# A change to a kernel

A Trainium2 kernel in raw Bass. Each change is traced through the code before it is run; then its result is given, and at the end why.

## The inputs

From the reference program:

~~~python
D_MODEL = 1024
BATCH = 1
SEQ = 512
DEPTH = 2
CHUNK = 64
Q_BLOCK = 128
EPS = 1e-6
MLA_HEADS = 8
QK_NOPE_DIM = 64
QK_ROPE_DIM = 32
V_HEAD_DIM = 64
Q_LORA_RANK = 768
KV_LORA_RANK = 256
ROPE_THETA = 10000.0
MLA_WIDTH = MLA_HEADS * V_HEAD_DIM
SSD_HEADS = 8
SSD_HEAD_DIM = 64
SSD_INNER = SSD_HEADS * SSD_HEAD_DIM
SSD_GROUPS = 2
SSD_STATE = 128
CONV_WIDTH = 4
CONV_DIM = SSD_INNER + 2 * SSD_GROUPS * SSD_STATE
MIX_WIDTH = MLA_WIDTH + SSD_INNER
D_FF = 4 * D_MODEL
IN_PROJ_DIM = Q_LORA_RANK + KV_LORA_RANK + QK_ROPE_DIM + SSD_INNER + CONV_DIM + SSD_HEADS
kernel_name = "hymba_mla_ssd_sandwich_trunk"
_drawn_inputs = setup_inputs
def setup_inputs(seed: int = 0) -> dict:
    key = jax.random.key(seed)
    ks = jax.random.split(key, 24)
    f32 = jnp.float32
    def normal(k, shape, scale):
        return jax.random.normal(k, shape, f32) * scale
    def gain(k, shape):
        return 1.0 + 0.02 * jax.random.normal(k, shape, f32)
    x = jax.random.normal(ks[0], (BATCH, SEQ, D_MODEL), f32)
    offset = jax.random.randint(ks[1], (BATCH, 1), 0, 4096, dtype=jnp.int32)
    positions = (offset + jnp.arange(SEQ, dtype=jnp.int32)[None, :]).astype(jnp.int32)
    dt0 = jnp.exp(jax.random.uniform(ks[2], (DEPTH, SSD_HEADS), f32)
                  * (math.log(0.1) - math.log(0.001)) + math.log(0.001))
    dt_bias = dt0 + jnp.log(-jnp.expm1(-dt0))
    a_log = jnp.log(jax.random.uniform(ks[3], (DEPTH, SSD_HEADS), f32, minval=1.0, maxval=16.0))
    return {
        "x": x,
        "positions": positions,
        "pre_mix_norm": gain(ks[4], (DEPTH, D_MODEL)),
        "w_in": normal(ks[5], (DEPTH, D_MODEL, IN_PROJ_DIM), D_MODEL ** -0.5),
        "q_norm": gain(ks[6], (DEPTH, Q_LORA_RANK)),
        "w_uq": normal(ks[7], (DEPTH, Q_LORA_RANK, MLA_HEADS * (QK_NOPE_DIM + QK_ROPE_DIM)), Q_LORA_RANK ** -0.5),
        "kv_norm": gain(ks[8], (DEPTH, KV_LORA_RANK)),
        "w_ukv": normal(ks[9], (DEPTH, KV_LORA_RANK, MLA_HEADS * (QK_NOPE_DIM + V_HEAD_DIM)), KV_LORA_RANK ** -0.5),
        "conv_w": normal(ks[10], (DEPTH, CONV_WIDTH, CONV_DIM), CONV_WIDTH ** -0.5),
        "conv_b": normal(ks[11], (DEPTH, CONV_DIM), 0.01),
        "dt_bias": dt_bias,
        "a_log": a_log,
        "d_skip": gain(ks[12], (DEPTH, SSD_HEADS)),
        "ssd_norm": gain(ks[13], (DEPTH, SSD_INNER)),
        "w_out": normal(ks[14], (DEPTH, MIX_WIDTH, D_MODEL), MIX_WIDTH ** -0.5),
        "post_mix_norm": gain(ks[15], (DEPTH, D_MODEL)),
        "pre_mlp_norm": gain(ks[16], (DEPTH, D_MODEL)),
        "w_up": normal(ks[17], (DEPTH, D_MODEL, D_FF), D_MODEL ** -0.5),
        "w_down": normal(ks[18], (DEPTH, D_FF, D_MODEL), D_FF ** -0.5),
        "post_mlp_norm": gain(ks[19], (DEPTH, D_MODEL)),
    }
def setup_inputs(seed=0):
    import zlib
    import numpy as np
    out = dict(_drawn_inputs(seed))
    spreads = {}
    factors = {'q_norm': 8.0,
     'kv_norm': 8.0,
     'conv_b': 3.862,
     'd_skip': 5.304,
     'ssd_norm': 2.941,
     'post_mix_norm': 2.701,
     'pre_mlp_norm': 3.117,
     'post_mlp_norm': 3.547}
    for name, (base, spread) in spreads.items():
        noise = np.random.default_rng([zlib.crc32(name.encode()), seed]).standard_normal(out[name].shape)
        drawn = base * np.exp(spread * noise) if base else spread * noise
        out[name] = __import__('jax').numpy.asarray(drawn.astype(out[name].dtype))
    for name, factor in factors.items():
        out[name] = (out[name] * factor).astype(out[name].dtype)
    return out
~~~

## The kernel

This version passes the check below. Parts that the changes do not touch are left out, as marked.

~~~python
from contextlib import ExitStack
import numpy as np
import concourse.bass as bass
from concourse import mybir
F32 = mybir.dt.float32
F32R = mybir.dt.float32r
BF16 = mybir.dt.bfloat16
I32 = mybir.dt.int32
ACT = mybir.ActivationFunctionType
ALU = mybir.AluOpType
AX = mybir.AxisListType.X
P = 128
EPS = 1e-6
NEG = -1e30
D_MODEL, SEQ, DEPTH = 1024, 512, 2
HEADS, NOPE, ROPE, VDIM = 8, 64, 32, 64
QK = NOPE + ROPE
Q_RANK, KV_RANK = 768, 256
S_HEADS, GROUPS, STATE, TAPS = 8, 2, 128, 4
INNER = S_HEADS * 64
# ... lines 21 to 23 left out
TT = SEQ // P
KD = D_MODEL // P
HG = S_HEADS // GROUPS
SCALE = float(QK) ** -0.5
C_KV = Q_RANK
C_KR = C_KV + KV_RANK
C_Z = C_KR + ROPE
C_XBC = C_Z + INNER
# ... lines 32 to 38 left out
N_UQ = N_IN
N_UKV = N_UQ + 3
N_OUT = N_UKV + 1
# ... lines 42 to 57 left out
    for _ in range(2):
# ... lines 59 to 63 left out
S_BANK = {3: (0, 0), 2: (1, 0), 0: (1, 384), 1: (2, 0)}
# ... lines 65 to 67 left out
T_BANK = {0: (3, 0), 1: (4, 0), 3: (4, 384), 2: (5, 0)}
T_AT = {0: 0, 1: 512, 3: 896, 2: 1024}
PACKED = 1280
def trunk(nc, A, consts, out):
    ctx = ExitStack()
    with ctx:
# ... lines 74 to 76 left out
        XH = sb("x_hi", [P, KD, SEQ], F32R)
        XL = sb("x_lo", [P, KD, SEQ], F32R)
        RAW = sb("w_raw", [P, RING, 2048])
        WH = sb("w_hi", [P, SPLIT, 2048], F32R)
        WL = sb("w_lo", [P, SPLIT, 2048], F32R)
        COS = sb("cos", [P, SEQ])
        SIN = sb("sin", [P, SEQ])
        POST = sb("post_w", [P, D_MODEL])
        CT = sb("consts", [P, N_CONST])
        VEC = sb("vec_rows", [N_VEC, P])
        VC = sb("vec_cols", [P, N_VEC])
        SCR = sb("scratch", [P, 3, SEQ])
        DTB = sb("dt_bias_b", [P, S_HEADS])
        ALOG = sb("a_log_b", [P, S_HEADS])
# ... lines 91 to 94 left out
        AHL = sb("a_halves", [P, 2, TT * S_HEADS], F32R)
        SQ = sb("squares", [P, SEQ])
        SQA = sb("squares_sum", [P, SEQ])
        SELB = sb("first_chunk", [1, P], BF16)
        MASKB = sb("mask_row", [1, CHUNK], BF16)
        DTT = sb("dt_small", [P, 8, TT * S_HEADS])
        DT, AA, CST = DTT[:, 0, :], DTT[:, 1, :], DTT[:, 2, :]
        CLX = sb("chunk_log", [P, 2, HG, TT])
# ... lines 103 to 106 left out
        def union(*variants):
            got, most = [], 0
            for v in variants:
                with ExitStack() as s:
                    got.append([sb(n, shape, dt, s) for n, shape, dt in v])
                most = max(most, sum(4 * int(np.prod(shape[1:])) for _, shape, _ in v))
            sb(variants[0][0][0] + "_zone", [P, most // 4])
            return got
        SM = sb("krope_dt", [40, SEQ])
        (CQ,), (V, PT0), (UTOK,), (RELU, SQR) = union(
            [("c_rows", [P, 8, SEQ], F32)],
            [("v", [P, TT, HEADS * VDIM], F32), ("p_t0", [P, PACKED], F32)],
# ... lines 119 to 131 stand in the diff
             ("act_lo", [P, 8, SEQ], F32R)],
# ... lines 133 to 135 left out
        PS = ctx.enter_context(nc.psum_tensor("ps", [P, 8, 512], F32))
        ident, tri, ones = CT[:, K_ID:K_ID + P], CT[:, K_TRI:K_TRI + P], CT[:, K_ONE:K_ONE + P]
# ... lines 138 to 150 stand in the diff
            return SIDE.index(item) % 2 if item in SIDE else 1 + (item - 1) % 5
        names = """raw0 raw1 raw2 raw3 params broad pre_w post_mlp hi_done lo_done w_used
# ... lines 153 to 159 left out
        S = {n: ctx.enter_context(nc.semaphore(n)) for n in names}
# ... lines 161 to 163 left out
        with nc.Block() as block:
            @block.sync
            def _(sp):
# ... lines 167 to 174 left out
                def step(ins):
                    n[0] += 1
                    ins.then_inc(boot_v, 1)
                    v.wait_ge(boot_v, n[0])
# ... lines 179 to 228 left out
        with nc.Fori(0, DEPTH) as layer:
            with nc.Block() as block:
# ... lines 231 to 233 left out
                def _(sp):
# ... lines 235 to 248 left out
                    small = w_view(RAW, 0, 0)
# ... lines 250 to 256 stand in the diff
                            for buf, name in ((DTB, "dt_bias"), (ALOG, "a_log"), (DSKB, "d_skip")):
                                sp.dma_start(buf[:, :], at(name).to_broadcast([P, S_HEADS])).then_inc(S["broad"], 16)
                            sp.dma_start(POST[:, :], at("post_mix_norm").to_broadcast([P, D_MODEL])
                                         ).then_inc(S["broad"], 16)
                    for i in range(3):
                        load(N_UQ + i, rows("w_uq", 256 * i, 256 * i + 256, 0, HEADS * QK))
# ... lines 263 to 269 stand in the diff
                            n = N_MLP + i
# ... lines 271 to 282 left out
                N_BROAD = 16 * 4
# ... lines 284 to 287 left out
                def _(pe):
                    def three(dst, w, x, start, stop):
                        for i, (a, b) in enumerate(((w[1], x[0]), (w[0], x[1]), (w[0], x[0]))):
                            last = pe.matmul(dst, a, b, start=start and i == 0, stop=stop and i == 2)
                        return last
# ... lines 293 to 305 left out
                    pe.wait_ge(S["params"], 5 * 16)
# ... lines 307 to 313 stand in the diff
                        wh, wl = held[n]
# ... lines 315 to 321 stand in the diff
                        elif m == 10:
# ... lines 323 to 346 stand in the diff
                        last.then_inc(S["btok"], 1)
                        for c in range(TT):
                            last = pe.matmul(PS[:, 3, P * c:P * c + P], XB[:, 4 + g, P * c:P * c + P],
                                             XB[:, 6 + g, P * c:P * c + P], start=True, stop=True)
                        last.then_inc(S["cb"], 1)
# ... lines 352 to 358 stand in the diff
                                    last = pe.matmul(PS[:, 4 + hh, P * c:P * c + P],
# ... lines 360 to 362 left out
                    def scan_x(g):
# ... lines 364 to 370 left out
                    def scan_states(g):
                        pe.wait_ge(S["bt"], g + 1)
                        pe.wait_ge(S["cbm"], g + 1)
                        for c in range(TT - 1):
                            pe.wait_ge(S["xdd"], 3 * g + c + 1)
                            pe.matmul(PS[:, 2 + c // 2, 256 * (c % 2):256 * (c % 2) + 256], BT[:, c, :], XDD[:, c, :],
                                      start=True, stop=True).then_inc(S["st_mm"], 1)
                    def scan_y(g):
                        pe.wait_ge(S["xd"], 2 * g + 2)
                        pe.wait_ge(S["yexp"], 2 * g + 2)
                        for jj in range(2):
                            for hl in range(2):
                                hh = 2 * jj + hl
# ... lines 384 to 389 left out
                        for jj in range(2):
                            for c in range(1, TT):
                                pe.wait_ge(S["st_ready"], 3 * g + c)
                                last = pe.matmul(PS[:, 4 + jj, P * c:P * c + P], ST[:, c - 1, P * jj:P * jj + P],
# ... lines 394 to 402 stand in the diff
                    pe.wait_ge(S["act_ev"], 1)
# ... lines 404 to 460 stand in the diff
                        if u < 2:
                            pe.wait_ge(S["q_rr"], u + 1)
                        elif u < 6:
                            pe.wait_ge(S["q_ev"], u - 1)
                        else:
                            pe.wait_ge(S["k_ev"], u - 5)
                        for k in range(2):
# ... lines 468 to 477 stand in the diff
                            pe.wait_ge(S["kro"], 1)
# ... lines 479 to 484 stand in the diff
                    pe.wait_ge(S["v_ev"], 4)
                    pe.wait_ge(S["ylo"], 4)
                    def scores(h):
                        for u, unit in enumerate(S_UNITS):
                            if h:
                                pe.wait_ge(S["p_done"], 3 * (h - 1) + u + 1)
                            for i in unit:
                                bank, col = S_BANK[i]
# ... lines 493 to 602 left out
                def _(a):
                    n_steps = [0]
                    def step(ins):
                        n_steps[0] += 1
                        ins.then_inc(S["act_step"], 1)
                        a.wait_ge(S["act_step"], n_steps[0])
# ... lines 609 to 632 left out
                    def rsqrt_wide(i):
                        a.wait_ge(S["rsb_x"], i + 1)
                        step(a.activation(SCR[:, 0, :], SCR[:, 2, :], ACT.Ln))
                        a.activation(SCR[:, 0, :], SCR[:, 0, :], ACT.Exp, scale=-0.5).then_inc(S["rsb_y"], 1)
# ... lines 637 to 651 left out
                    def out_of_bank(m):
# ... lines 653 to 659 left out
                                         scale=VC[:, V_CW + 24 + c:V_CW + 25 + c]).then_inc(S["conv0"], 1)
# ... lines 661 to 667 stand in the diff
                            elif i >= 2:
                                a.wait_ge(S["sq_add"], min(i - 1, 5))
                            a.activation((SQA if i in (0, 6) else SQ)[:, :], src, ACT.Square).then_inc(S["act_ev"], 1)
                    for m in range(9):
                        if m == 0 or m % 2:
                            hi((m + 1) // 2 + 1)
# ... lines 674 to 687 stand in the diff
                        out_of_bank(m)
                    def b_tokens(g):
                        a.wait_ge(S["btok"], g + 1)
                        a.activation(BT[:, :, :], PS[:, 2, :].rearrange("p (c n) -> p c n", c=TT), ACT.Copy
                                     ).then_inc(S["bt"], 1)
                    def decays(g):
                        if g:
                            a.wait_ge(S["y_n"], 2)
                        for jj in range(2):
# ... lines 697 to 701 left out
                            for hh in (2 * jj, 2 * jj + 1):
# ... lines 703 to 709 stand in the diff
                    def y_squares(g):
# ... lines 711 to 777 stand in the diff
# ... lines 778 to 844 left out
                def _(v):
                    n_steps = [0]
                    def step(ins):
                        n_steps[0] += 1
                        ins.then_inc(S["dve_step"], 1)
                        v.wait_ge(S["dve_step"], n_steps[0])
                    def lo(n, q=None):
                        v.wait_ge(S["hi_done"], n + 1 if q is None else q * 8 + n + 1)
                        for (raw, h, l), last in cuts(n):
                            ins = v.tensor_tensor(l, raw, f32(h), ALU.subtract)
                            if last:
                                ins.then_inc(S["lo_done"], 1)
# ... lines 857 to 888 left out
                    def rsqrt_wide(i, src, count):
                        x, y, r = SCR[:, 2, :], SCR[:, 0, :], SCR[:, 1, :]
                        v.tensor_scalar(x, src, 1 / count, EPS, ALU.mult, ALU.add).then_inc(S["rsb_x"], 1)
                        v.wait_ge(S["rsb_y"], i + 1)
                        step(v.tensor_tensor(r, y, y, ALU.mult))
                        step(v.scalar_tensor_tensor(r, r, -0.5, x, ALU.mult, ALU.mult))
                        step(v.scalar_tensor_tensor(r, r, 1.5, y, ALU.add, ALU.mult))
# ... lines 896 to 900 left out
                    for t in range(TT):
# ... lines 902 to 912 stand in the diff
                                ins = v.scalar_tensor_tensor(XB[:, c, s:SEQ], PS[:, in_bank(c + 1), 0:SEQ - s],
# ... lines 914 to 917 left out
                        if n == 1:
# ... lines 919 to 923 left out
# ... lines 924 to 962 stand in the diff
                            chp = lambda w: w.rearrange("p (c h d) -> p c h d", c=2, h=HG)
                            dt4 = th(DT)[:, 2 * i:2 * i + 2, HG * g:HG * g + HG].unsqueeze(3).to_broadcast([P, 2, HG, 64])
                            v.tensor_tensor(XD[:, 2 * i:2 * i + 2, :].rearrange("p c (h d) -> p c h d", h=HG),
                                            chp(PS[:, 4 + i, :]), dt4, ALU.mult).then_inc(S["xd"], 1)
# ... lines 967 to 985 left out
                    def outputs(g):
                        v.wait_ge(S["zs"], g + 1)
                        for jj in range(2):
# ... lines 989 to 996 left out
                            step(v.tensor_tensor(y[:, P:SEQ], y[:, P:SEQ], SCR[:, 0, P:SEQ], ALU.add))
# ... lines 998 to 1004 stand in the diff
                                                   ALU.mult, ALU.mult).then_inc(S["y_n"], 1)
# ... lines 1006 to 1040 stand in the diff
                    step(v.tensor_tensor(SCR[r, 1, :], PS[r, 7, :], SIN[r, :], ALU.mult))
# ... lines 1042 to 1075 stand in the diff
                            v.wait_ge(S["pv"], h - 1)
# ... lines 1077 to 1150 left out
                def _(g_):
                    g_.sem_inc(S["down_done"], 1)
                    g_.sem_inc(S["a_done"], 4)
# ... lines 1154 to 1160 stand in the diff
                    def x_dt_decay(g):
                        g_.wait_ge(S["e_ready"], HG * (g + 1))
                        for c in range(TT - 1):
                            g_.wait_ge(S["xd"], 2 * g + c // 2 + 1)
                            end = E[:, :, P * c + P - 1:P * c + P].to_broadcast([P, HG, 64])
# ... lines 1166 to 1177 stand in the diff
                        for f in range(8):
                            g_.wait_ge(S["act_hi"], q * 8 + f + 1)
# ... lines 1180 to 1182 left out
        with nc.Block() as block:
            @block.sync
            def _(sp):
# ... lines 1186 to 1206 left out
~~~

## The check

Each version is built for the chip and then run in the instruction-level simulator with its race detector on. The run must end, and the outputs must be finite and agree with the reference within bounds. A version can fail by a data race, a semaphore race, a deadlock, NaN or inf, wrong values, a read of memory that it has not written, or a refusal by the build. The simulator fills memory that was never written with NaN and refuses most reads of bytes that still belong to an earlier tile. The race detector takes semaphore waits and drains, with what follows from them, as order. Queue order serves between TensorE's matmuls and transposes, except in the row-tile case below; on another engine it does not order a compute instruction's write after an earlier compute instruction's read, whatever the distance. It also counts as data races, when nothing orders them, two engines on one PSUM bank and 32-partition quadrant, reads included; two matmuls from different row tiles of one tiling mode into one bank and quadrant; and two Pool instructions in which different Q7 cores both read or both write the same 16 partitions, the cores being counted from each operand's start partition. A wait on an engine's compute instruction covers its earlier compute instructions. Most reads of SBUF or PSUM bytes last written under another tensor's name are refused, padding included.

## Change 1, to the kernel above

~~~diff
--- before.py
+++ after.py
@@ -119,13 +119,12 @@
             [("u_tok", [P, TT, D_MODEL], F32)],
             [("relu", [P, 2, SEQ], F32), ("relu_sq", [P, 2, SEQ], F32)],
         )
-        (XB, ZS, E, XD, XDD, BT, CBM, ST, Y), (Q, K, CH, CL), (_q, _k, PR, PT1), (MACC, AH, AL), (_, PREB) = union(
+        (XB, ZS, E, XD, XDD, BT, CBM, ST, Y), (Q, K), (_q, _k, PR, PT1), (MACC, AH, AL), (_, PREB) = union(
             [("xbc", [P, 8, SEQ], F32), ("z_silu", [P, 4, SEQ], F32), ("decay", [P, HG, SEQ], F32),
              ("xdt", [P, TT, HG * 64], F32), ("xdt_dec", [P, TT - 1, HG * 64], F32),
              ("b_tok", [P, TT, STATE], F32), ("cb", [P, SEQ], F32),
              ("state", [P, TT - 1, HG * 64], F32), ("y", [P, 2, SEQ], F32)],
-            [("q", [QK, HEADS, SEQ], F32), ("k", [QK, HEADS, SEQ], F32),
-             ("c_hi", [P, 4, SEQ], F32R), ("c_lo", [P, 4, SEQ], F32R)],
+            [("q", [QK, HEADS, SEQ], F32), ("k", [QK, HEADS, SEQ], F32)],
             [("q_", [QK, HEADS, SEQ], F32), ("k_", [QK, HEADS, SEQ], F32),
              ("probs", [P, 2, PACKED], F32), ("p_t1", [P, PACKED], F32)],
             [("mlp_acc", [P, TT, D_MODEL], F32), ("act_hi", [P, 8, SEQ], F32R),
@@ -138,13 +137,16 @@
         swap = CT[:, K_SWAP:K_SWAP + P]
         def f32(ap):
             return ap.bitcast(F32)
-        SIDE = [9, 10, 11, 12, 13, 14, 15, 16, 17, "q", 18, 19, "kv", 20]
-        Z_TILES = (9, 10, 19, 20)
-        KV_BANK = (4, 5, 0, 1, 2, 3, 4, 5)
+        SIDE = [9, 10, 11, 12, 13, 14, 15, 16, 17, "q", 18, 19, 20]
+        Z_TILES = (9, 10, 17, 18)
+        C_TILES = (11, 12, 13, 14, 15, 16, 19, 20)
+        KV_BANK = (4, 5, 2, 3, 0, 1, 4, 5)
         NORMS = ([(0, t) for t in range(TT)] + [(1, 0), (1, 1), (2, 0), (1, 2), (2, 1), (1, 3), (2, 2), (2, 3)]
                  + [(3, t) for t in range(TT)])
         def nth(i, t):
             return NORMS.index((i, t)) + 1
+        def c_slot(i):
+            return (i + 2) % 8
         def in_bank(item):
             if item == 0:
                 return 0
@@ -250,7 +252,8 @@
                     sp.dma_start(small[:, :, 0:ROPE], rows("w_in", 0, D_MODEL, C_KR, C_Z)).then_inc(S["raw0"], 16)
                     sp.dma_start(small[:, :, ROPE:40],
                                  rows("w_in", 0, D_MODEL, C_DT, C_DT + S_HEADS)).then_inc(S["raw0"], 16)
-                    starts = [C_XBC + 256 * i for i in range(4)] + [C_Z] + [256 * i for i in range(4)] + [C_Z + 256]
+                    starts = ([C_XBC + 256 * i for i in range(4)] + [C_Z] + [256 * i for i in range(3)]
+                              + [C_Z + 256, C_KV])
                     for i, c in enumerate(starts):
                         load(1 + i, rows("w_in", 0, D_MODEL, c, c + 256))
                         if i == 1:
@@ -263,7 +266,7 @@
                     load(N_UKV, rows("w_ukv", 0, KV_RANK, 0, HEADS * (NOPE + VDIM)))
                     for i, (k, _) in enumerate(OUT_ROWS):
                         load(N_OUT + i, rows("w_out", P * k, P * k + 256, 0, D_MODEL))
-                    sp.wait_ge(S["kv_done"], 8)
+                    sp.wait_ge(S["y_n"], 4)
                     sp.dma_start(PREB[:, :], at("pre_mlp_norm").to_broadcast([P, D_MODEL])).then_inc(S["pre_w"], 16)
                     with sp.Fori(0, QUARTERS) as q:
                         for i in range(8):
@@ -307,7 +310,7 @@
                     pe.transpose(PS[:, 7, 0:N_VEC], VEC[:, :], ident[0:N_VEC, 0:N_VEC]).then_inc(S["vec_t"], 1)
                     transpose_norm(0)
                     held = {}
-                    def in_tile(m):
+                    def in_tile(m, k0=0, k1=KD):
                         n = (m + 1) // 2
                         if n not in held:
                             held[n] = weights(n)
@@ -315,7 +318,9 @@
                         c0, c1 = (0, 40) if m == 0 else (P * ((m + 1) % 2), P * ((m + 1) % 2) + P)
                         if m == 0:
                             pe.wait_ge(S["xl"], 2 * TT)
-                        if 6 <= m < 9:
+                        if k0:
+                            pass
+                        elif 6 <= m < 9:
                             pe.wait_ge(S["conv3"], m - 5)
                         elif m == 9:
                             pe.wait_ge(S["act_ev"], 1)
@@ -323,24 +328,19 @@
                             pe.wait_ge(S["conv3"], 6)
                         elif m > 10:
                             before_side(m)
-                        for k in range(KD):
+                        for k in range(k0, k1):
                             last = three(PS[0:c1 - c0, in_bank(m), :], (wh[:, k, c0:c1], wl[:, k, c0:c1]),
                                          (XH[:, k, :], XL[:, k, :]), k == 0, k == KD - 1)
-                        last.then_inc(S["proj"], 1)
+                        if k1 == KD:
+                            last.then_inc(S["proj"], 1)
                     def before_side(item):
                         holder = SIDE[SIDE.index(item) - 2]
-                        if isinstance(holder, int):
+                        if holder == "q":
+                            pe.wait_ge(S["rsb_x"], 2)
+                        else:
                             pe.wait_ge(S["act_ev"], holder - 7)
-                        else:
-                            pe.wait_ge(S["rsb_x"], {"q": 2, "kv": 3}[holder])
-                    def side_squares(which):
-                        before_side(which)
-                        pe.wait_ge(S["sq_add"], 5 if which == "q" else 6)
-                        pe.matmul(PS[:, in_bank(which), :], ones, SQA[:, :], start=True, stop=True
-                                  ).then_inc(S["cssq"], 1)
                     def scan_begin(g):
                         if g:
-                            pe.wait_ge(S["rsb_x"], 1)
                             pe.wait_ge(S["st_ready"], 3)
                         for c in range(TT):
                             last = pe.transpose(PS[:, 2, P * c:P * c + P], XB[:, 4 + g, P * c:P * c + P], ident)
@@ -352,7 +352,11 @@
                     def scan_decay(g):
                         if g:
                             pe.wait_ge(S["y_done"], 2)
+                        else:
+                            pe.wait_ge(S["conv3"], 5)
                         for hh in range(HG):
+                            if g and hh == HG - 1:
+                                pe.wait_ge(S["rsb_x"], 1)
                             for c in range(TT):
                                 col = S_HEADS * c + HG * g + hh
                                 for half in (1, 0):
@@ -394,9 +398,10 @@
                                                  XB[:, 6 + g, P * c:P * c + P], start=True, stop=True)
                             last.then_inc(S["yo"], 1)
                     def scan_squares(g):
+                        pe.wait_ge(S["y_done"], 2 * g + 2)
                         for jj in range(2):
                             pe.wait_ge(S["ysq"], 2 * g + jj + 1)
-                            last = pe.matmul(PS[:, 3, :], ones, SCR[:, 1 + jj, :], start=(jj == 0), stop=(jj == 1))
+                            last = pe.matmul(PS[:, 7, :], ones, SCR[:, 1 + jj, :], start=(jj == 0), stop=(jj == 1))
                         last.then_inc(S["yssq"], 1)
                     for m in range(3):
                         in_tile(m)
@@ -404,57 +409,64 @@
                     for t in range(TT):
                         last = pe.transpose(PS[:, 6, 8 * t:8 * t + 8], SM[32:40, P * t:P * t + P], ident[32:40, 32:40])
                     last.then_inc(S["dt_t"], 1)
-                    for m in range(3, 10):
+                    for m in range(3, 6):
                         in_tile(m)
-                    pe.wait_ge(S["xb"], 8)
-                    scan_begin(0)
                     pe.wait_ge(S["a_ready"], 1)
                     pe.matmul(PS[:, 7, 0:32], tri, AA, start=True, stop=True).then_inc(S["cst"], 1)
-                    in_tile(10)
+                    in_tile(6)
+                    in_tile(7)
                     pe.wait_ge(S["cst_ready"], 1)
                     pe.wait_ge(S["a_hi"], 2)
                     scan_decay(0)
+                    in_tile(8)
+                    in_tile(9)
+                    pe.wait_ge(S["xb"], 8)
+                    scan_begin(0)
+                    scan_x(0)
+                    in_tile(10)
+                    scan_states(0)
                     in_tile(11)
+                    scan_y(0)
+                    scan_begin(1)
                     in_tile(12)
-                    scan_x(0)
+                    scan_squares(0)
+                    scan_decay(1)
                     in_tile(13)
-                    scan_states(0)
                     in_tile(14)
-                    scan_y(0)
+                    scan_x(1)
                     in_tile(15)
-                    scan_squares(0)
-                    scan_begin(1)
+                    scan_states(1)
                     in_tile(16)
-                    scan_decay(1)
                     in_tile(17)
-                    side_squares("q")
-                    scan_x(1)
+                    scan_y(1)
+                    before_side("q")
+                    pe.wait_ge(S["sq_add"], 5)
+                    pe.matmul(PS[:, in_bank("q"), :], ones, SQA[:, :], start=True, stop=True).then_inc(S["cssq"], 1)
                     in_tile(18)
-                    scan_states(1)
                     in_tile(19)
-                    scan_y(1)
-                    side_squares("kv")
                     in_tile(20)
                     scan_squares(1)
-                    pe.wait_ge(S["y_done"], 4)
-                    pe.matmul(PS[0:ROPE, 7, :], swap[0:ROPE, 0:ROPE], SM[0:ROPE, :], start=True, stop=True
-                              ).then_inc(S["kswap"], 1)
                     pe.wait_ge(S["act_ev"], 13)
-                    pe.wait_ge(S["rsb_x"], 4)
                     for i in range(3):
                         n = N_UQ + i
                         wh, wl = weights(n)
                         for k in range(2):
                             pe.wait_ge(S["cl"], 2 * i + k + 1)
-                            s = (2 * i + k) % 4
-                            for mt in (4, 5, 0, 1, 2, 3):
+                            s = c_slot(2 * i + k)
+                            for mt in ((4, 5, 2, 3, 0, 1) if i == 2 and k == 1 else range(6)):
                                 cols = slice(P * mt, P * mt + P)
                                 last = three(PS[:, mt, :], (wh[:, k, cols], wl[:, k, cols]),
-                                             (CH[:, s, :], CL[:, s, :]), i + k == 0, i == 2 and k == 1)
+                                             (XH[:, s, :], XL[:, s, :]), i + k == 0, i == 2 and k == 1)
                                 if i == 2 and k == 1:
                                     last.then_inc(S["q_done"], 1)
                         if i < 2:
                             last.then_inc(S["w_used"], 1)
+                        if i == 0:
+                            pe.wait_ge(S["sq_add"], 6)
+                            pe.matmul(PS[:, 6, :], ones, SQA[:, :], start=True, stop=True).then_inc(S["cssq"], 1)
+                            pe.wait_ge(S["rsb_x"], 3)
+                            pe.matmul(PS[0:ROPE, 7, :], swap[0:ROPE, 0:ROPE], SM[0:ROPE, :], start=True, stop=True
+                                      ).then_inc(S["kswap"], 1)
                     pe.wait_ge(S["cl"], 8)
                     wh, wl = weights(N_UKV)
                     for u in range(8):
@@ -468,10 +480,10 @@
                             if u < 4:
                                 cols = slice(P * u, P * u + P)
                                 last = three(PS[:, KV_BANK[u], :], (wh[:, k, cols], wl[:, k, cols]),
-                                             (CH[:, 2 + k, :], CL[:, 2 + k, :]), k == 0, k == 1)
+                                             (XH[:, k, :], XL[:, k, :]), k == 0, k == 1)
                             else:
                                 toks = slice(P * (u - 4), P * (u - 4) + P)
-                                last = three(PS[:, KV_BANK[u], :], (CH[:, 2 + k, toks], CL[:, 2 + k, toks]),
+                                last = three(PS[:, KV_BANK[u], :], (XH[:, k, toks], XL[:, k, toks]),
                                              (wh[:, k, 512:1024], wl[:, k, 512:1024]), k == 0, k == 1)
                         last.then_inc(S["kv_done"], 1)
                         if u == 1:
@@ -479,6 +491,7 @@
                             for t in range(2):
                                 pe.matmul(PS[:, 6 + t, :], swap, SCR[:, t, :], start=True, stop=True
                                           ).then_inc(S["qswap"], 1)
+                    pe.wait_ge(S["q_ev"], 4)
                     pe.wait_ge(S["q_rc"], 4)
                     pe.wait_ge(S["q_rd"], 4)
                     pe.wait_ge(S["k_ev"], 4)
@@ -661,7 +674,7 @@
                         elif m in Z_TILES:
                             a.activation(ZS[:, Z_TILES.index(m), :], src, ACT.Copy).then_inc(S["act_ev"], 1)
                         else:
-                            i = m - 11
+                            i = C_TILES.index(m)
                             a.activation(CQ[:, i, :], src, ACT.Copy)
                             if i == 6:
                                 a.wait_ge(S["cssq"], 1)
@@ -674,14 +687,16 @@
                         out_of_bank(m)
                         if m >= 2:
                             silu_x(m - 2)
+                        if m == 4:
+                            a.preload_act_table_set("natural_log_exp_and_others")
+                            a.wait_ge(S["broad"], N_BROAD)
+                            a.activation(ALOG[:, :], ALOG[:, :], ACT.Exp)
+                            a.wait_ge(S["dt_n"], 1)
+                            a.activation(DTT[:, 5, :], DTT[:, 4, :], ACT.Exp).then_inc(S["dt_e"], 1)
+                            a.wait_ge(S["dt_n"], 2)
+                            a.activation(DTT[:, 7, :], DTT[:, 6, :], ACT.Ln).then_inc(S["dt_l"], 1)
                     silu_x(7)
                     a.preload_act_table_set("natural_log_exp_and_others")
-                    a.wait_ge(S["broad"], N_BROAD)
-                    a.activation(ALOG[:, :], ALOG[:, :], ACT.Exp)
-                    a.wait_ge(S["dt_n"], 1)
-                    a.activation(DTT[:, 5, :], DTT[:, 4, :], ACT.Exp).then_inc(S["dt_e"], 1)
-                    a.wait_ge(S["dt_n"], 2)
-                    a.activation(DTT[:, 7, :], DTT[:, 6, :], ACT.Ln).then_inc(S["dt_l"], 1)
                     def chunk_then(m):
                         if m % 2:
                             hi((m + 1) // 2 + 1)
@@ -703,7 +718,7 @@
                                 a.activation(E[:, hh, :], E[:, hh, :], ACT.Exp).then_inc(S["e_ready"], 1)
                         a.activation(CLX[:, g], CLX[:, g], ACT.Exp).then_inc(S["cdx"], 1)
                     def z_silu(g):
-                        a.wait_ge(S["act_ev"], 13 if g else 3)
+                        a.wait_ge(S["act_ev"], 11 if g else 3)
                         a.activation(ZS[:, 2 * g:2 * g + 2, :], ZS[:, 2 * g:2 * g + 2, :], ACT.Silu
                                      ).then_inc(S["zs"], 1)
                         a.preload_act_table_set("natural_log_exp_and_others")
@@ -711,67 +726,66 @@
                         for jj in range(2):
                             a.wait_ge(S["y_done"], 2 * g + jj + 1)
                             a.activation(SCR[:, 1 + jj, :], Y[:, jj, :], ACT.Square).then_inc(S["ysq"], 1)
+                    decays(0)
+                    b_tokens(0)
                     chunk_then(9)
-                    b_tokens(0)
                     chunk_then(10)
-                    decays(0)
                     chunk_then(11)
+                    z_silu(0)
+                    b_tokens(1)
+                    y_squares(0)
                     chunk_then(12)
-                    z_silu(0)
+                    rsqrt_wide(0)
                     chunk_then(13)
+                    decays(1)
                     chunk_then(14)
-                    y_squares(0)
                     chunk_then(15)
-                    rsqrt_wide(0)
-                    b_tokens(1)
                     chunk_then(16)
-                    decays(1)
                     chunk_then(17)
                     rsqrt_wide(1)
                     chunk_then(18)
+                    z_silu(1)
                     chunk_then(19)
+                    y_squares(1)
+                    chunk_then(20)
+                    def c_high(i):
+                        a.wait_ge(S["proj"], 21)
+                        a.wait_ge(S["cqn"], i + 1)
+                        a.activation(XH[:, c_slot(i), :], CQ[:, i, :], ACT.Copy).then_inc(S["ch"], 1)
+                    for i in range(6):
+                        c_high(i)
                     rsqrt_wide(2)
-                    chunk_then(20)
-                    z_silu(1)
-                    y_squares(1)
+                    hi(N_UQ + 1)
                     rsqrt_wide(3)
-                    a.wait_ge(S["proj"], 21)
+                    hi(N_UQ + 2)
+                    c_high(6)
+                    c_high(7)
+                    hi(N_UKV)
+                    a.wait_ge(S["kro"], 1)
+                    for t in range(2):
+                        a.wait_ge(S["q_done"], t + 1)
+                        a.activation(SCR[:, t, :], PS[:, 4 + t, :], ACT.Copy).then_inc(S["q_rr"], 1)
+                    def q_nope(j):
+                        a.activation(Q[0:NOPE, 2 * j, :], PS[0:64, j, :], ACT.Copy)
+                        a.activation(Q[0:NOPE, 2 * j + 1, :], PS[64:128, j, :], ACT.Copy).then_inc(S["q_ev"], 1)
+                    for j in (2, 3):
+                        a.wait_ge(S["q_done"], j + 1)
+                        q_nope(j)
+                    a.wait_ge(S["q_done"], 6)
                     for k in range(4):
                         a.wait_ge(S["y_n"], k + 1)
                         a.activation(XH[:, 4 + k, :], XB[:, k, :], ACT.Copy).then_inc(S["yhi"], 1)
-                    def c_high(i):
-                        if i == 0:
-                            a.wait_ge(S["y_done"], 4)
-                        if i == 4 or i == 6:
-                            a.wait_ge(S["w_used"], (i - 4) // 2 + 1)
-                        a.wait_ge(S["cqn"], i + 1)
-                        a.activation(CH[:, i % 4, :], CQ[:, i, :], ACT.Copy).then_inc(S["ch"], 1)
+                    hi(N_OUT)
+                    a.wait_ge(S["ylo"], 4)
+                    for j in (0, 1):
+                        q_nope(j)
+                    a.wait_ge(S["q_ro"], 1)
                     for i in range(4):
-                        c_high(i)
-                    for n in range(N_UQ, N_OUT):
-                        hi(n + 1)
-                        if n < N_UQ + 2:
-                            for i in range(2):
-                                c_high(4 + 2 * (n - N_UQ) + i)
-                        elif n == N_UQ + 2:
-                            a.wait_ge(S["kro"], 1)
-                            for t in range(2):
-                                a.wait_ge(S["q_done"], t + 1)
-                                a.activation(SCR[:, t, :], PS[:, 4 + t, :], ACT.Copy).then_inc(S["q_rr"], 1)
-                            a.wait_ge(S["ylo"], 4)
-                            for j in range(4):
-                                a.wait_ge(S["q_done"], j + 3)
-                                a.activation(Q[0:NOPE, 2 * j, :], PS[0:64, j, :], ACT.Copy)
-                                a.activation(Q[0:NOPE, 2 * j + 1, :], PS[64:128, j, :], ACT.Copy
-                                             ).then_inc(S["q_ev"], 1)
-                        else:
-                            a.wait_ge(S["q_ro"], 1)
-                            for i in range(4):
-                                a.activation(Q[NOPE:QK, i, :], SCR[ROPE * i:ROPE * i + ROPE, 0, :],
-                                             ACT.Copy).then_inc(S["q_rc"], 1)
-                            for t in range(TT):
-                                a.wait_ge(S["kv_done"], 5 + t)
-                                a.activation(V[:, t, :], PS[:, KV_BANK[4 + t], :], ACT.Copy).then_inc(S["v_ev"], 1)
+                        a.activation(Q[NOPE:QK, i, :], SCR[ROPE * i:ROPE * i + ROPE, 0, :], ACT.Copy
+                                     ).then_inc(S["q_rc"], 1)
+                    for t in range(TT):
+                        a.wait_ge(S["kv_done"], 5 + t)
+                        a.activation(V[:, t, :], PS[:, KV_BANK[4 + t], :], ACT.Copy).then_inc(S["v_ev"], 1)
                     hi(N_OUT + 1)
                     def p_transposed(h):
                         if h >= 2:
@@ -902,11 +916,22 @@
                         x_low(0, t)
                     th = lambda w: w.rearrange("p (t h) -> p t h", t=TT)
                     every_t = lambda w: w.unsqueeze(1).to_broadcast([P, TT, S_HEADS])
+                    def decay_logs(g):
+                        for hh in range(HG):
+                            v.wait_ge(S["csb"], HG * g + hh + 1)
+                            bank = PS[:, 4 + hh, :]
+                            for c in range(TT):
+                                col = S_HEADS * c + HG * g + hh
+                                v.tensor_scalar(E[:, hh, P * c:P * c + P], bank[:, P * c:P * c + P],
+                                                CST[:, col:col + 1], 0.0, ALU.subtract, ALU.min)
+                            v.tensor_copy(CLX[:, g, hh, :], bank[:, P - 1:SEQ:P]).then_inc(S["dd"], 1)
                     lo(1)
                     v.wait_ge(S["vc"], 1)
                     for n in range(1, 5):
                         lo(n + 1)
                         for c in (2 * n - 2, 2 * n - 1):
+                            if c == 7:
+                                decay_logs(0)
                             v.wait_ge(S["conv0"], c + 1)
                             for s in range(1, TAPS):
                                 w = V_CW + 8 * (TAPS - 1 - s) + c
@@ -924,39 +949,31 @@
                             step(v.tensor_tensor(th(DT), th(PS[:, 6, 0:32]), every_t(DTB[:, :]), ALU.add))
                             step(v.tensor_scalar(DTT[:, 3, :], DT, -1.0, None, ALU.mult))
                             v.tensor_tensor(DTT[:, 4, :], DT, DTT[:, 3, :], ALU.min).then_inc(S["dt_n"], 1)
-                    v.wait_ge(S["dt_e"], 1)
-                    v.tensor_scalar(DTT[:, 6, :], DTT[:, 5, :], 1.0, None, ALU.add).then_inc(S["dt_n"], 1)
-                    v.wait_ge(S["dt_n"], 2)
-                    step(v.tensor_scalar(DTT[:, 3, :], DTT[:, 6, :], 1.0, 1e-30, ALU.subtract, ALU.max))
-                    step(v.reciprocal(DTT[:, 3, :], DTT[:, 3, :]))
-                    v.wait_ge(S["dt_l"], 1)
-                    step(v.tensor_tensor(DTT[:, 3, :], DTT[:, 3, :], DTT[:, 5, :], ALU.mult))
-                    step(v.tensor_tensor(DTT[:, 3, :], DTT[:, 3, :], DTT[:, 7, :], ALU.mult))
-                    step(v.scalar_tensor_tensor(DT, DT, 0.0, DTT[:, 3, :], ALU.max, ALU.add))
-                    v.scalar_tensor_tensor(th(AA), th(DT), -1.0, every_t(ALOG[:, :]), ALU.mult, ALU.mult
-                                           ).then_inc(S["a_ready"], 1)
-                    v.wait_ge(S["a_ready"], 1)
-                    v.tensor_copy(AHL[:, 0, :], AA).then_inc(S["a_hi"], 1)
-                    v.wait_ge(S["a_hi"], 1)
-                    v.tensor_tensor(AHL[:, 1, :], AA, f32(AHL[:, 0, :]), ALU.subtract).then_inc(S["a_hi"], 1)
-                    lo(6)
-                    v.wait_ge(S["cst"], 1)
-                    v.tensor_copy(CST, PS[:, 7, 0:32]).then_inc(S["cst_ready"], 1)
-                    v.wait_ge(S["cst_ready"], 1)
+                        elif n == 2:
+                            v.wait_ge(S["dt_e"], 1)
+                            v.tensor_scalar(DTT[:, 6, :], DTT[:, 5, :], 1.0, None, ALU.add).then_inc(S["dt_n"], 1)
+                            v.wait_ge(S["dt_n"], 2)
+                            step(v.tensor_scalar(DTT[:, 3, :], DTT[:, 6, :], 1.0, 1e-30, ALU.subtract, ALU.max))
+                            step(v.reciprocal(DTT[:, 3, :], DTT[:, 3, :]))
+                            v.wait_ge(S["dt_l"], 1)
+                            step(v.tensor_tensor(DTT[:, 3, :], DTT[:, 3, :], DTT[:, 5, :], ALU.mult))
+                            step(v.tensor_tensor(DTT[:, 3, :], DTT[:, 3, :], DTT[:, 7, :], ALU.mult))
+                            step(v.scalar_tensor_tensor(DT, DT, 0.0, DTT[:, 3, :], ALU.max, ALU.add))
+                            v.scalar_tensor_tensor(th(AA), th(DT), -1.0, every_t(ALOG[:, :]), ALU.mult, ALU.mult
+                                                   ).then_inc(S["a_ready"], 1)
+                            v.wait_ge(S["a_ready"], 1)
+                            v.tensor_copy(AHL[:, 0, :], AA).then_inc(S["a_hi"], 1)
+                            v.wait_ge(S["a_hi"], 1)
+                            v.tensor_tensor(AHL[:, 1, :], AA, f32(AHL[:, 0, :]), ALU.subtract).then_inc(S["a_hi"], 1)
+                        elif n == 3:
+                            v.wait_ge(S["cst"], 1)
+                            v.tensor_copy(CST, PS[:, 7, 0:32]).then_inc(S["cst_ready"], 1)
+                            v.wait_ge(S["cst_ready"], 1)
                     def masked_cb(g):
                         v.wait_ge(S["cb"], g + 1)
                         blocks = lambda w: w.rearrange("p (c l) -> p c l", c=TT)
                         v.tensor_tensor(blocks(CBM[:, :]), blocks(PS[:, 3, :]),
                                         tri.unsqueeze(1).to_broadcast([P, TT, P]), ALU.mult).then_inc(S["cbm"], 1)
-                    def decay_logs(g):
-                        for hh in range(HG):
-                            v.wait_ge(S["csb"], HG * g + hh + 1)
-                            bank = PS[:, 4 + hh, :]
-                            for c in range(TT):
-                                col = S_HEADS * c + HG * g + hh
-                                v.tensor_scalar(E[:, hh, P * c:P * c + P], bank[:, P * c:P * c + P],
-                                                CST[:, col:col + 1], 0.0, ALU.subtract, ALU.min)
-                            v.tensor_copy(CLX[:, g, hh, :], bank[:, P - 1:SEQ:P]).then_inc(S["dd"], 1)
                     def x_dt(g):
                         for i in range(2):
                             v.wait_ge(S["xs_t"], 2 * g + i + 1)
@@ -998,7 +1015,7 @@
                             v.tensor_tensor(y, y, ZS[:, j, :], ALU.mult).then_inc(S["y_done"], 1)
                     def outputs_normalised(g, i):
                         v.wait_ge(S["yssq"], g + 1)
-                        rsqrt_wide(i, PS[:, 3, :], INNER // GROUPS)
+                        rsqrt_wide(i, PS[:, 7, :], INNER // GROUPS)
                         for jj in range(2):
                             w = V_SSD + 2 * g + jj
                             v.scalar_tensor_tensor(XB[:, 2 * g + jj, :], Y[:, jj, :], VC[:, w:w + 1], SCR[:, 1, :],
@@ -1006,35 +1023,37 @@
                     def c_normalised(which, i):
                         tiles, count = (range(6), Q_RANK) if which == "q" else (range(6, 8), KV_RANK)
                         v.wait_ge(S["cssq"], 1 if which == "q" else 2)
-                        rsqrt_wide(i, PS[:, in_bank(which), :], count)
+                        rsqrt_wide(i, PS[:, in_bank("q") if which == "q" else 6, :], count)
                         for c in tiles:
                             v.scalar_tensor_tensor(CQ[:, c, :], CQ[:, c, :], VC[:, V_Q + c:V_Q + c + 1], SCR[:, 1, :],
                                                    ALU.mult, ALU.mult).then_inc(S["cqn"], 1)
+                    def c_low(i):
+                        v.wait_ge(S["ch"], i + 1)
+                        v.tensor_tensor(XL[:, c_slot(i), :], CQ[:, i, :], f32(XH[:, c_slot(i), :]), ALU.subtract
+                                        ).then_inc(S["cl"], 1)
                     masked_cb(0)
-                    decay_logs(0)
                     x_dt(0)
-                    lo(7)
+                    lo(6)
                     block_scores(0)
                     states(0)
+                    lo(7)
+                    outputs(0)
+                    masked_cb(1)
+                    outputs_normalised(0, 0)
                     lo(8)
-                    outputs(0)
-                    outputs_normalised(0, 0)
+                    decay_logs(1)
+                    x_dt(1)
                     lo(9)
-                    masked_cb(1)
-                    decay_logs(1)
-                    c_normalised("q", 1)
-                    x_dt(1)
-                    lo(10)
                     block_scores(1)
                     states(1)
+                    lo(10)
+                    c_normalised("q", 1)
+                    outputs(1)
                     lo(11)
-                    c_normalised("kv", 2)
-                    outputs(1)
-                    outputs_normalised(1, 3)
-                    for k in range(4):
-                        v.wait_ge(S["yhi"], k + 1)
-                        v.tensor_tensor(XL[:, 4 + k, :], XB[:, k, :], f32(XH[:, 4 + k, :]), ALU.subtract
-                                        ).then_inc(S["ylo"], 1)
+                    for i in range(6):
+                        c_low(i)
+                    outputs_normalised(1, 2)
+                    lo(N_UQ + 1)
                     v.wait_ge(S["kswap"], 1)
                     r = slice(0, ROPE)
                     v.tensor_tensor(SCR[r, 2, :], SM[r, :], COS[r, :], ALU.mult)
@@ -1042,34 +1061,32 @@
                     step(v.tensor_tensor(SCR[r, 2, :], SCR[r, 2, :], SCR[r, 1, :], ALU.add))
                     v.tensor_copy(K[NOPE:QK, :, :], SCR[r, 2, :].unsqueeze(1).to_broadcast([ROPE, HEADS, SEQ])
                                   ).then_inc(S["kro"], 1)
-                    def c_low(i):
-                        v.wait_ge(S["ch"], i + 1)
-                        v.tensor_tensor(CL[:, i % 4, :], CQ[:, i, :], f32(CH[:, i % 4, :]), ALU.subtract
-                                        ).then_inc(S["cl"], 1)
+                    c_normalised("kv", 3)
+                    lo(N_UQ + 2)
+                    c_low(6)
+                    c_low(7)
+                    lo(N_UKV)
+                    for k in range(4):
+                        v.wait_ge(S["yhi"], k + 1)
+                        v.tensor_tensor(XL[:, 4 + k, :], XB[:, k, :], f32(XH[:, 4 + k, :]), ALU.subtract
+                                        ).then_inc(S["ylo"], 1)
+                    for u in range(4):
+                        v.wait_ge(S["kv_done"], u + 1)
+                        v.tensor_copy(K[0:NOPE, 2 * u, :], PS[0:64, KV_BANK[u], :])
+                        v.tensor_copy(K[0:NOPE, 2 * u + 1, :], PS[64:128, KV_BANK[u], :]
+                                      ).then_inc(S["k_ev"], 1)
+                        if u in (1, 2):
+                            t = u - 1
+                            v.wait_ge(S["qswap"], t + 1)
+                            step(v.tensor_tensor(SCR[:, 2, :], SCR[:, t, :], COS[:, :], ALU.mult))
+                            step(v.tensor_tensor(SCR[:, t, :], PS[:, 6 + t, :], SIN[:, :], ALU.mult))
+                            v.tensor_tensor(SCR[:, t, :], SCR[:, t, :], SCR[:, 2, :], ALU.add
+                                            ).then_inc(S["q_ro"], 1)
+                            v.wait_ge(S["q_ro"], t + 1)
                     for i in range(4):
-                        c_low(i)
-                    for n in range(N_UQ, N_OUT):
-                        lo(n + 1)
-                        if n < N_UQ + 2:
-                            for i in range(2):
-                                c_low(4 + 2 * (n - N_UQ) + i)
-                        elif n == N_OUT - 1:
-                            for u in range(4):
-                                v.wait_ge(S["kv_done"], u + 1)
-                                v.tensor_copy(K[0:NOPE, 2 * u, :], PS[0:64, KV_BANK[u], :])
-                                v.tensor_copy(K[0:NOPE, 2 * u + 1, :], PS[64:128, KV_BANK[u], :]
-                                              ).then_inc(S["k_ev"], 1)
-                                if u in (1, 2):
-                                    t = u - 1
-                                    v.wait_ge(S["qswap"], t + 1)
-                                    step(v.tensor_tensor(SCR[:, 2, :], SCR[:, t, :], COS[:, :], ALU.mult))
-                                    step(v.tensor_tensor(SCR[:, t, :], PS[:, 6 + t, :], SIN[:, :], ALU.mult))
-                                    v.tensor_tensor(SCR[:, t, :], SCR[:, t, :], SCR[:, 2, :], ALU.add
-                                                    ).then_inc(S["q_ro"], 1)
-                                    v.wait_ge(S["q_ro"], t + 1)
-                            for i in range(4):
-                                v.tensor_copy(Q[NOPE:QK, 4 + i, :], SCR[ROPE * i:ROPE * i + ROPE, 1, :]
-                                              ).then_inc(S["q_rd"], 1)
+                        v.tensor_copy(Q[NOPE:QK, 4 + i, :], SCR[ROPE * i:ROPE * i + ROPE, 1, :]
+                                      ).then_inc(S["q_rd"], 1)
+                    lo(N_OUT)
                     lo(N_OUT + 1)
                     def p_transposed(h):
                         if h >= 2:
@@ -1154,7 +1171,7 @@
                     g_.sem_inc(S["act_lo"], 2)
                     g_.sem_inc(S["down_free"], 8)
                     def add_squares(i):
-                        g_.wait_ge(S["act_ev"], i + 4)
+                        g_.wait_ge(S["act_ev"], C_TILES[i] - 7)
                         if i > 1:
                             g_.wait_ge(S["sq_add"], i - 1 if i < 6 else 5)
                         g_.tensor_tensor(SQA[:, :], SQA[:, :], SQ[:, :], ALU.add).then_inc(S["sq_add"], 1)
@@ -1166,12 +1183,12 @@
                             g_.tensor_tensor(XDD[:, c, :].rearrange("p (h d) -> p h d", h=HG),
                                              XD[:, c, :].rearrange("p (h d) -> p h d", h=HG), end, ALU.mult
                                              ).then_inc(S["xdd"], 1)
-                    add_squares(1)
                     x_dt_decay(0)
-                    for i in range(2, 6):
+                    for i in range(1, 4):
                         add_squares(i)
                     x_dt_decay(1)
-                    add_squares(7)
+                    for i in (4, 5, 7):
+                        add_squares(i)
                     g_.wait_ge(S["o_done"], TT)
                     g_.memset(MACC[:, :, :], 0.0).then_inc(S["macc0"], 1)
                     with g_.Fori(0, QUARTERS) as q:
~~~

### Trace

1. The diff, hunk by hunk.
 - Union: `CH`/`CL` are dropped; Q and K remain in that variant.
 - Tables: `SIDE` loses "kv"; `Z_TILES` becomes 9, 10, 17, 18; `C_TILES` and `c_slot` are new; `KV_BANK` is permuted.
 - SP: weight chunks are reordered, and the `PREB` load waits `y_n` 4 instead of `kv_done` 8.
 - PE: the scans and tiles are reordered, `scan_squares` moves to bank 7, the kv sum moves to bank 6, the kswap matmul moves behind the first w_uq pass, and c operands come from `XH`/`XL`.
 - ACT: the dt exp/ln moves into m == 4, the chunk/scan order is new, and c_high, the q copies and yhi are reordered.
 - DVE: the dt chain and `decay_logs(0)` move into the conv loop, and the tail is reordered.
 - Pool: `add_squares` indices and order change.

2. Tile bookkeeping. Chunks n = 1..10 are four XBC, Z, three C_q, Z+256, C_KV. So m = 9, 10 and 17, 18 are z, m = 11..16 are c 0..5, and m = 19, 20 are c 6, 7, matching `Z_TILES` and `C_TILES`. Tile m gives `act_ev` m-7: z_silu(1) waits 11, which is m = 18. `add_squares(1)` waits 12-7 = 5 and `add_squares(7)` waits 20-7 = 13. The counts agree.

3. Does `XH` get overwritten while still read? c i goes to slots 2,3,4,5,6,7,0,1. `c_high` waits `proj` 21, so every in-projection matmul is finished. Slots 4..7 are reused by yhi after `a.wait_ge(S["q_done"], 6)`, and `q_done` is incremented on all six last-pass outputs, which covers the reads of both `XH` and `XL`. `ylo` follows `yhi`. Closed.

4. PSUM around the early scan. `scan_decay(0)` writes banks 4..7: `conv3` 5 frees 4 and 5 (m = 4, 5), `a_ready` covers the dt read of bank 6, and `cst_ready` covers bank 7. For g = 0, `scan_squares` writes bank 7 after `y_done` 2; `scan_decay(1)` waits `rsb_x` 1 before hh = 3, and `rsb_x` sits on the DVE instruction that reads bank 7. `scan_begin(1)` waits `st_ready` 3 before reusing banks 2 and 3. Kswap in bank 7 waits `rsb_x` 3, the second group's bank read. The kv sum in bank 6 is behind `y_done` 4. Closed as far as printed lines show; the body of `scan_x` is left out.

5. Deadlock through the ACT order? ACT: decays(0), b_tokens(0), chunk 9 (hi 6). DVE reaches lo(6) after `x_dt(0)`, fed by `scan_x(0)`, which PE issues before in_tile(11). Chunk 14 waits `sq_add` 2, chunk 15 waits 3; Pool adds 1..3 come before `x_dt_decay(1)`. Chunk 16 waits `sq_add` 4, behind `x_dt_decay(1)`, which needs `e_ready` 8 (decays(1), after chunk 13) and `xd` 4 (`scan_x(1)`, after in_tile(14)). That progresses. At the tail hi(N_UQ+2) needs at most the first w_uq pass, which needs `cl` 2; DVE issues those before `outputs_normalised(1, 2)`. No cycle appears; the slot waits inside `hi` are left out.

6. Q/K zone. K's 16 KiB lies over `ZS` and `E`; its first write follows `kswap`, whose PE queue already passed `y_done` 4. Q heads 4..7 lie over `XB` tiles 4..7, dead once `scan_y(1)` finishes, covered by `q_done`. Q heads 0..3 lie over `XB` 0..3; `a.wait_ge(S["ylo"], 4)` precedes q_nope(0) and q_nope(1). `PREB` after `y_n` 4 finds Y dead; its exact offset is left out.

7. The shared `SCR` rows in the DVE tail. The order is now `outputs_normalised(1, 2)`, `lo(N_UQ + 1)`, the kswap block, `c_normalised("kv", 3)`. The question is whether each rewrite of `SCR` waits for the last DVE read, since the check does not let DVE queue order place a write after an earlier read.
 First site: `outputs_normalised` ends with two `scalar_tensor_tensor` reading `SCR[:, 1, :]`, incrementing `y_n` to 3 and 4. Next comes `lo(N_UQ + 1)`, which waits only `hi_done`, then `v.wait_ge(S["kswap"], 1)`, then `v.tensor_tensor(SCR[r, 2, :], ...)`, and then `step(v.tensor_tensor(SCR[r, 1, :], PS[r, 7, :], ...))`, a write of `SCR[0:32, 1, :]`.
 Does `kswap` cover `y_n` 4? PE waits `cl` 1 and 2 for pass 0 (both earlier on DVE), `sq_add` 6 and `rsb_x` 3, the first instruction of the rsqrt. No PE wait on `y_n` comes before it.
 Does `hi_done` for N_UQ+1 cover it? ACT runs c_high(0..5), `rsqrt_wide(2)`, then hi(N_UQ+1); its printed waits there are `cqn` and `rsb_x`. ACT's `y_n` 3 and 4 waits come only at the yhi loop, far later. The `step` wait comes after the write, not before it. So this read and write are unordered by the printed waits. Before the change `v.wait_ge(S["yhi"], k + 1)` stood between them and ACT's yhi had waited on `y_n` 4; that loop now sits after lo(N_UKV).

8. Second site, with nothing hidden between. `v.tensor_copy(K[NOPE:QK, :, :], SCR[r, 2, :]...)` reads `SCR[0:32, 2, :]` and increments `kro`. The next DVE work is `c_normalised("kv", 3)`: `v.wait_ge(S["cssq"], 2)`, then in `rsqrt_wide` `v.tensor_scalar(x, src, ...)` with `x = SCR[:, 2, :]`.
 `cssq` 2 is incremented by the PE matmul issued before the kswap matmul, hence before the K copy was even released by `kswap`. It cannot cover that copy. Nothing on DVE waits `kro`; ACT's and PE's `kro` waits come later and do not return through `cssq`. The write to `SCR[0:32, 2, :]` is therefore unordered with the K copy's read. Earlier, the next `SCR[:, 2, :]` write followed `qswap`, which follows `q_rr`, which follows ACT's wait on `kro`.

9. Could the DVE's own behaviour close this? The Trainium skill's Vector engine page describes a DRAIN between DVE ops but calls it a start-to-start gap and not a data-visibility fence. The check counts only semaphore waits and explicit drains, and none that covers the copy stands between it and the `tensor_scalar`.

10. Other `SCR` reuse. `c_normalised("q", 1)` rewrites row 1 after `rsb_y` 2; ACT reached that after decays(1)'s `y_n` 2 wait, so it is ordered. y_squares(1) writes rows 1 and 2 after `y_done` 3 and 4, which cover the earlier cqn reads on DVE. These close.

11. Weighing. Tile counts, PSUM banks, `XH` reuse and progress hold on the printed lines. Two DVE write-after-read pairs lost their covering waits: `SCR` row 1 after `y_n` 4, met first, and `SCR` row 2 after the K copy, the firmer one because every line between is printed. Both are independent of schedule. The forecast is a reported data race on `scratch` in the first layer.

Verdict before the run: it fails with a data race (chance of passing: 5 in 100).

### Result

The version failed with a data race.

~~~text
RaceCondition: Single-core race (core 0)
WRITE(scratch) without proper synchronization with prior op READ(scratch) which is DVE instruction #201, but this WRITE is only synchronized with DVE instructions through #199.
Prior Instruction I-3358 : DVE TensorScalarPtr out=[dt.float32@xbc_set+1536:[[4096, 128], [1, 512]]] in=[dt.float32@y_set+512:[[1024, 128], [1, 512]], dt.float32@vec_cols_set+51:[[52, 128], [1, 1]], dt.float32@scratch_set+512:[[1536, 128], [1, 512]]] op0=AluOpType.mult reverse0=False op1=AluOpType.mult reverse1=False apply_transpose=False is_tensor_scalar_addr=False is_scalar_tensor_tensor=True is_tensor_tensor_scan=False negate_second_output=False  update:S[y_n]++1
Current Instruction I-3366 : DVE TensorTensor out=[dt.float32@scratch_set+512:[[1536, 32], [1, 512]]] in=[dt.float32@ps_set+3584:[[4096, 32], [1, 512]], dt.float32@sin_set:[[512, 32], [1, 512]]] op=AluOpType.mult  update:S[dve_step]++1
~~~

## Trying a fix

Step 7 found this fault: #201 is the second `y_n` instruction of `outputs_normalised(1, 2)`, reading `scratch_set+512`, row 1, and the current write is the `SIN` product into that row, ordered only through #199. A repair needs a `y_n` 4 wait there, and a `kro` wait for step 8's pair.

~~~diff
--- before.py
+++ after.py
@@ -1055,4 +1055,5 @@
                     outputs_normalised(1, 2)
                     lo(N_UQ + 1)
+                    v.wait_ge(S["y_n"], 4)
                     v.wait_ge(S["kswap"], 1)
                     r = slice(0, ROPE)
@@ -1062,4 +1063,5 @@
                     v.tensor_copy(K[NOPE:QK, :, :], SCR[r, 2, :].unsqueeze(1).to_broadcast([ROPE, HEADS, SEQ])
                                   ).then_inc(S["kro"], 1)
+                    v.wait_ge(S["kro"], 1)
                     c_normalised("kv", 3)
                     lo(N_UQ + 2)
~~~

`y_n` 4 completes the last row 1 reads before the `SIN` product, and `kro` 1 completes the K copy before `rsqrt_wide` rewrites row 2. Both counts come from earlier DVE instructions, so neither wait can form a cycle or change a count. Later `SCR` rewrites have `step`, `cqn`, `qswap` or `q_ro` order. The risk is a second fault in the reordered tail or in left-out slot and bank lines, which the first one hid; passing is still the likelier end. Chance of passing: 77 in 100.

The patched version passed the check.

The run confirms that the race is gone and that nothing else in the reordered tail fails in the simulator; the version was not run on a chip. The patch cures the fault and keeps all of change 1. It adds two DVE waits, one for the end of `outputs_normalised(1, 2)` and one for the K copy. No run tested the `kro` wait alone, so its need rests on step 8. The printed lines show no further place to mend.

## Why change 1 failed

The check's rule decides: on DVE, queue order does not order a write after an earlier read, only semaphore waits or drains do. Before change 1 the `yhi` loop protected row 1, and row 2 was safe because the kv rsqrt stood ahead of the K copy and the next write of row 2 waited on `qswap`, which follows ACT's wait on `kro`.

Harm on a chip is unlikely: the Trainium skill's PSUM page calls VectorE's queue strict FIFO, and the stale cases on its VectorE page are reads after writes. This is an inference; no run on a chip tested it.

The trace in hindsight. The forecast before the run was right, and step 7 decided it. Step 7's list of ACT's printed waits leaves out `a.wait_ge(S["proj"], 21)` in `c_high`, which is met before the row 1 read and does not cover it either. Step 8's second pair was not reached by the failing run; the patched version waits on `kro` for it. Steps 4, 5 and 6 leaned in part on left-out lines: the body of `scan_x`, the slot waits inside `hi`, and the offset of `PREB`. The patched version's pass suggests those hold in the simulator.

To carry over. When a reorder moves a loop whose semaphore waits also ordered a reused scratch row, check every later write to that row for a wait or drain that covers the last read before it. This check does not accept queue order for that pair, when both are compute instructions, on any engine but TensorE.
